# A change to a kernel

A Trainium2 kernel in raw Bass. Each change is traced through the code before it is run; then its result is given, and at the end why.

## The inputs

From the reference program:

~~~python
D_MODEL = 1024
BATCH = 1
SEQ = 512
DEPTH = 2
DEC_BATCH = 8
DEC_SEQ = 8
PAST_LEN = 4096
PAGE_SIZE = 128
N_EVEN = (DEPTH + 1) // 2
N_ODD = DEPTH // 2
MIX_W = D_MODEL
GROUP_W = MIX_W // 2
H_A = 4
DK_A = GROUP_W // H_A
DV_A = GROUP_W // H_A
CONV_W = 4
CHUNK_A = 64
HD_B = 64
H_B = GROUP_W // HD_B
LR_W = 64
LR_A = 64
LR_G = 128
GN_EPS = 64e-5
H_C = 4
DV_C = GROUP_W // H_C
DK_C = DV_C // 2
LR_GK = 16
GLA_NORM = 16.0
CHUNK_C = 16
H_D = 4
DV_D = GROUP_W // H_D
DK_D = DV_D // 2
CHUNK_D = 64
D_FF = ((8 * D_MODEL // 3 + 255) // 256) * 256
N_MOD = 9
EPS = 1e-6
QK_A = H_A * DK_A
V_A = H_A * DV_A
A_WIDTHS = (QK_A, QK_A, V_A, H_A, H_A, V_A)
V_B = H_B * HD_B
B_WIDTHS = (V_B, V_B, V_B, LR_W, LR_A, LR_G)
QK_C = H_C * DK_C
V_C = H_C * DV_C
C_WIDTHS = (QK_C, QK_C, V_C, LR_GK, V_C)
QK_D = H_D * DK_D
V_D = H_D * DV_D
D_WIDTHS = (QK_D, QK_D, V_D, H_D, H_D, V_D)
P_A = sum(A_WIDTHS)
P_B = sum(B_WIDTHS)
P_C = sum(C_WIDTHS)
P_D = sum(D_WIDTHS)
P_EVEN = P_A + P_B
~~~

The reference program's inputs, by name, type and shape:

~~~text
x_prompt: float32 [1, 512, 1024]
x_sample: float32 [8, 8, 1024]
c_prompt: float32 [1, 1024]
c_sample: float32 [8, 1024]
state_xbuf_even: float32 [1, 8, 3, 1024]
state_delta: float32 [1, 8, 4, 128, 128]
state_rwkv: float32 [1, 8, 8, 64, 64]
state_gla: float32 [1, 8, 4, 64, 128]
state_mlstm_c: float32 [1, 8, 4, 64, 128]
state_mlstm_n: float32 [1, 8, 4, 64]
state_mlstm_m: float32 [1, 8, 4]
w_mod: float32 [2, 1024, 9216]
b_mod: float32 [2, 9216]
norm_gain: float32 [2, 3, 1024]
final_gain: float32 [1024]
w_ffn_gate: float32 [2, 2, 1024, 2816]
w_ffn_up: float32 [2, 2, 1024, 2816]
w_ffn_down: float32 [2, 2, 2816, 1024]
w_in_even: float32 [1, 1024, 3848]
w_out_even: float32 [1, 1024, 1024]
conv_w: float32 [1, 4, 1536]
a_log: float32 [1, 4]
dt_bias: float32 [1, 4]
gain_a: float32 [1, 128]
mu_b: float32 [1, 1792]
w0_b: float32 [1, 512]
w_w2: float32 [1, 64, 512]
a0_b: float32 [1, 512]
w_a2: float32 [1, 64, 512]
w_g2: float32 [1, 128, 512]
k_k: float32 [1, 512]
k_a: float32 [1, 512]
r_k: float32 [1, 8, 64]
lnx_gain: float32 [1, 512]
lnx_bias: float32 [1, 512]
w_in_odd: float32 [1, 1024, 3096]
w_out_odd: float32 [1, 1024, 1024]
w_gk2: float32 [1, 16, 256]
b_gk: float32 [1, 256]
gain_c: float32 [1, 128]
b_i: float32 [1, 4]
b_f: float32 [1, 4]
gain_d: float32 [1, 128]
~~~

## The kernel

This version passes the check below. Parts that the changes do not touch are left out, as marked.

~~~python
import concourse.bass as bass
from concourse import mybir
F32 = mybir.dt.float32
F32R = mybir.dt.float32r
ACT = mybir.ActivationFunctionType
ALU = mybir.AluOpType
P = 128
D = 1024
KT = D // P
TP = 512
NSEQ = 8
TS = 8
# ... lines 13 to 53 left out
BASE = ("ident", "ones")
# ... lines 55 to 65 left out
class Modulation:
# ... lines 67 to 95 left out
    def copy(self, act):
        act.wait_ge(self.done, self.steps)
        width = self.per * P
        if self.parts == 2:
            act.activation(self.by_vector.rearrange("p (a n) -> p a n", a=2), two_halves(self.k.psum_pair(3), width), ACT.Copy)\
# ... lines 101 to 103 left out
    def turn(self, pe):
        pe.wait_ge(self.copied, 1)
        for part, bank in enumerate(self.banks):
            for b in range(self.per):
                at = (part * self.per + b) * P
                last = pe.transpose(self.k.psum[bank][:, b * P:(b + 1) * P], self.by_vector[:, at:at + P],
                                    self.k.mask("ident"))
        last.then_inc(self.turned, 1)
    def finish(self, dve):
# ... lines 113 to 115 left out
        for part, bank in enumerate(self.banks):
            first = self.tiles[0] + part * 4 * per
            tiles = slice(first, first + 4 * per)
# ... lines 119 to 142 left out
TAIL_SKEW = {"down": 3, "out": 5}
# ... lines 144 to 151 left out
class Unit:
    def __init__(self, stage, m, sides, nth):
        self.stage, self.kind, self.m, self.sides, self.nth = stage, stage.kind, m, sides, nth
        self.pieces, self.seven = [], None
    def cols(self):
        return slice(self.stage.edges[self.sides[0]], self.stage.edges[self.sides[-1] + 1])
class Stage:
    def __init__(self, kind, sublayer, edges, source=None):
        self.kind, self.sublayer, self.edges, self.source = kind, sublayer, edges, source
        self.units, self.of = [], {}
        n = TILES[kind]
        self.row = [(m + {"up": UP_FIRST, "proj_odd": NARROW}.get(kind, 0)) % n for m in range(n)]
    def earlier(self, u, back):
        at = self.row.index(u.m) - back
        return max(self.of[self.row[at], a].nth for a in u.sides) + 1 if at >= 0 else 0
    def ended(self, back):
        return self.of[self.row[-1 - back], 0].nth + 1
    def sevens(self):
        return [u for u in self.units if u.seven is not None]
    @property
    def first(self):
        return self.units[0].pieces[0][0]
    @property
    def last(self):
        return self.units[-1].pieces[-1][0]
    def side_first(self, a):
        return next(u.pieces[0][0] for u in self.units if a in u.sides)
    def side_last(self, a):
        return [u.pieces[-1][0] for u in self.units if a in u.sides][-1]
def order_of(stage, skewed_head):
    row, both = stage.row, (0, 1)
    if stage.kind in TAIL_SKEW:
        at = len(row) - TAIL_SKEW[stage.kind]
# ... lines 185 to 187 left out
class Piece:
    def __init__(self, u, raw, ready, place, free_behind, nth_split):
        self.u, self.raw, self.ready, self.place = u, raw, ready, place
        self.free_behind, self.nth_split = free_behind, nth_split
        self.width = raw.shape[1] if raw is not None else 0
# ... lines 193 to 196 left out
class SevenProducts:
    def __init__(self, k, s, stage, norm, number):
        self.k, self.stage, self.norm = k, stage, norm
# ... lines 200 to 204 left out
        b11, b21, b12, b22 = (norm.temp[a][:, half] for a in range(2) for half in (lower, upper))
        self.b11, self.b21, self.b12, self.b22 = b11, b21, b12, b22
        self.mixed = {"t3": b22, "t1": b12, "t2": b11, "t4": b21}
        self.high = {"t2": low(10), "t3": low(14), "t1": low(18), "t4": norm.high[1][:, lower]}
        self.low = {"t2": low(12), "t3": low(16), "t1": low(20), "t4": norm.low[1][:, lower]}
        self.order = ("t3", "t1", "t2", "t4")
    def shift(self, act, a, kt, shifted):
        width = self.norm.prompt[a + 1] - self.norm.prompt[a]
        at = self.norm.temp[a][:, kt, 0:width]
        act.activation(at, at, ACT.Identity, bias=self.norm.mod[:, kt, 0:1]).then_inc(shifted, 1)
# ... lines 215 to 233 left out
    which = sublayer // 3 * 2 + sublayer % 3 // 2
# ... lines 235 to 240 left out
class Norm:
    def __init__(self, k, s, number, stage, after, mod):
        self.k, self.stage, self.after, self.mod_of = k, stage, after, mod
        self.even = stage.kind == "proj_even"
        self.summed, self.rooted, self.inverse = (s.sem(f"n{number}_{n}") for n in ("summed", "rooted", "inverse"))
# ... lines 246 to 257 left out
            [low[:, :, 0:e[1]], tiled(k.low_r[:, KT * T:KT * (T + e[2] - e[1])])]
        self.prompt = (0, self.edges[1], TP)
        n = self.in_one = TP - self.edges[1]
        s1 = self.temp[1][:, :, n:].rearrange("p k (s t) -> p k s t", s=NSEQ)
        self.padded, self.samples = s1, s1[:, :, :, PAD:] if self.even else s1
        if self.even:
            self.xbuf_loaded, self.padding, self.last_rows = s.sem("xbuf_loaded"), s.sem("padding"), s.sem("last_rows")
            self.xbuf_stored = s.sem("xbuf_stored")
    def tokens(self, kt, a):
# ... lines 267 to 277 stand in the diff
        act.wait_ge(self.summed, a + 1)
        act.activation(k.square[:, lo:hi], k.psum_pair(2)[:, a, 0:hi - lo], ACT.Sqrt, bias=k.eps[:, 0:1],
                       scale=1.0 / D).then_inc(self.rooted, 1)
        yield
        width = self.prompt[a + 1] - self.prompt[a]
        if a == 1:
            yield
            act.wait_ge(self.scaled[1], 3)
            if self.even:
# ... lines 287 to 295 left out
    def reciprocal(self, dve, a):
        lo, hi = self.edges[a], self.edges[a + 1]
        dve.wait_ge(self.rooted, a + 1)
        dve.reciprocal(self.k.rows[:, lo:hi], self.k.square[:, lo:hi]).then_inc(self.inverse, 1)
# ... lines 300 to 350 left out
class Final:
    def __init__(self, k, s, after):
        self.k, self.after, self.edges = k, after, after.edges
        self.summed, self.rooted, self.inverse, self.scaled, self.stored = (
            s.sem(f"final_{n}") for n in ("summed", "rooted", "inverse", "scaled", "stored"))
    sum_features = Norm.sum_features
    def act(self, act, a):
        k = self.k
        lo, hi = self.edges[a], self.edges[a + 1]
        act.wait_ge(self.summed, a + 1)
        act.activation(k.square[:, lo:hi], k.psum_pair(2)[:, a, 0:hi - lo], ACT.Sqrt, bias=k.eps[:, 0:1],
                       scale=1.0 / D).then_inc(self.rooted, 1)
        yield
    def dve(self, dve, a):
        k = self.k
        lo, hi = self.edges[a], self.edges[a + 1]
        dve.wait_ge(self.rooted, a + 1)
        dve.reciprocal(k.rows[:, lo:hi], k.square[:, lo:hi]).then_inc(self.inverse, 1)
        dve.wait_ge(self.inverse, a + 1)
        yield
        for kt in range(KT):
            at = slice(kt * T + lo, kt * T + hi)
            dve.scalar_tensor_tensor(out=k.big_buf[:, at], in0=k.x[:, at], scalar=k.par("final_gain")[:, kt:kt + 1],
                                     in1=k.rows[:, lo:hi], op0=ALU.mult, op1=ALU.mult).then_inc(self.scaled, 1)
            yield
    def store(self, sp, a):
        lo, hi = self.edges[a], self.edges[a + 1]
        for half in range(2):
            sp.wait_ge(self.scaled, a * KT + (half + 1) * KT // 2)
            tiles = slice(half * KT // 2, (half + 1) * KT // 2)
            sp.dma_start(self.k.io["y_out"][:, tiles, lo:hi],
                         self.k.big_buf[:, 0:KT * T].rearrange("p (k t) -> p k t", t=T)[:, tiles, lo:hi])\
# ... lines 383 to 404 left out
class OddGates:
    def __init__(self, k, s, stage, mod):
        self.k, self.stage, self.mod = k, stage, mod
# ... lines 408 to 414 left out
        self.ig, self.fg, self.m = row(k.big_buf[:, 29 * T:30 * T]), row(spare), row(k.square)
        self.igm = self.floor = self.fg
        small = 6 * D + 2 * T
        self.before, self.m0, self.bound, self.m_last = (
# ... lines 419 to 421 left out
        self.q = Schedule(s, pe=["gk0", "gk1", "cols"],
                          act=["soft_f", "ends_m", "ends_e", "soft_x", "cols"],
                          dve=["gates", "fg", "ig", "clear", "lf0", "lf", "fsum", "lfm", "bound1", "bound2", "igm", "cut_f",
                               "cut_i", "m", "floor", "m_last", "a", "before0", "before", "fm", "w_p", "w_s", "e_p", "e_s",
# ... lines 426 to 443 left out
    def gate_product(self, pe, i):
        did, after = self.q.did, self.q.after
# ... lines 446 to 450 left out
        for a in range(2):
            last = pe.matmul(self.k.psum_pair(3)[:, a, 0:HALF], self.w2[:, i * P:(i + 1) * P],
                             self.narrow[0:16, a * HALF:(a + 1) * HALF], start=True, stop=True)
        last.then_inc(*did("pe", f"gk{i}"))
    def columns(self, pe):
# ... lines 456 to 458 left out
        for c in range(NCH):
            pe.transpose(k.psum[6][:, c * P:(c + 1) * P], self.col_rows[:, c * P:(c + 1) * P], k.mask("ident"))
        for g in range(2):
            last = pe.matmul(k.psum[7][64 * g:64 * g + 64, 0:P], self.col_rows[:, TP:T], k.mask("ident"),
# ... lines 463 to 465 left out
        did, after = self.q.did, self.q.after
# ... lines 467 to 473 left out
        did, after = self.q.did, self.q.after
# ... lines 475 to 478 left out
        did, after = self.q.did, self.q.after
# ... lines 480 to 496 left out
        did, after = self.q.did, self.q.after
# ... lines 498 to 506 left out
        did, after = self.q.did, self.q.after
# ... lines 508 to 528 left out
    def rows_of_m(self, dve):
        k, m = self.k, self.m
        did, after = self.q.did, self.q.after
# ... lines 532 to 539 left out
        dve.memset(self.before[:, 0:1], 0.0).then_inc(*did("dve", "before0"))
        dve.tensor_copy(self.before[:, 1:NCH], m[:, CH - 1:TP - 1:CH]).then_inc(*did("dve", "before"))
        tt(rfm, self.fsum, m, ALU.subtract).then_inc(*did("dve", "fm"))
        w("fm")
        tt(chunked(rw), chunked(rfm), self.before[:, :, None].to_broadcast([4, NCH, CH]), ALU.add)\
# ... lines 545 to 550 left out
    def shifted(self, dve, i):
        dve.wait_ge(*self.q.after("pe", f"gk{i}"))
        dve.tensor_scalar(self.x[:, i * T:(i + 1) * T].rearrange("p (a t) -> p a t", a=2),
                          two_halves(self.k.psum_pair(3), HALF), self.k.par("b_gk")[:, i:i + 1], None, ALU.add)\
            .then_inc(*self.q.did("dve", f"x{i}"))
    def log_decays(self, dve):
        did, after = self.q.did, self.q.after
# ... lines 558 to 574 left out
class MixerConstants:
    def __init__(self, k):
        self.k, self.landed = k, k.nc.alloc_semaphore("constants_landed")
    def load(self, sp, lo, hi):
        sp.dma_start(self.k.consts[:, lo:hi], self.k.io["consts_in"][:, lo:hi]).then_inc(self.landed, 16)
def dense_chain(k, stages, begin=False, final=False, early=None, constants=None):
# ... lines 581 to 594 left out
    first_part, two_sums = k.consts[:, at:at + HALF], k.square.rearrange("p (a t) -> p a t", a=2)
# ... lines 596 to 598 left out
    with nc.cleanup_on_exit():
        s = Phase(nc)
        landed = (early.landed if early else []) + [s.sem(f"w_landed{b}") for b in range(early.count if early else 0, RAW)]
        high_done, low_done, piece_done = (s.sem(n) for n in ("w_high_done", "w_low_done", "piece_done"))
        silu_done, act_done, act_high_done, act_low_done = (
            s.sem(n) for n in ("silu_done", "act_done", "act_high_done", "act_low_done"))
        sample_done, taken, squared, added = (s.sem(n) for n in ("sample_done", "taken", "squared", "added"))
# ... lines 606 to 615 left out
        nth, pieces, loads, ends, sevens = {}, [], [], {}, []
# ... lines 617 to 624 left out
        def add_piece(u, raw_block, ready, lo, hi, extra=None):
            place = extra
            if place is None:
# ... lines 628 to 630 left out
            if extra is not None:
                behind = max(behind, u.stage.units[0].pieces[0][0] - 1)
# ... lines 633 to 635 left out
            u.pieces.append((i, lo, hi))
            pieces.append(Piece(u, raw_block, ready, place, behind, len(splits)))
        def add_again(u, earlier):
            for i, lo, hi in earlier.pieces:
                last_use[pieces[i].place] = len(pieces)
                u.pieces.append((len(pieces), lo, hi))
                pieces.append(Piece(u, None, None, pieces[i].place, None, pieces[i].nth_split))
        for number, stage in enumerate(stages):
            kind = "res" if stage.kind in TAIL_SKEW else stage.kind
            for m, sides in order_of(stage, begin or number > 0):
                u = Unit(stage, m, sides, nth.get(kind, 0))
                nth[kind] = u.nth + 1
                stage.units.append(u)
                again = stage.kind == "up" and sides == (1,)
                earlier = stage.of.get((m, 0))
                for a in sides:
                    stage.of[m, a] = u
# ... lines 653 to 666 left out
                else:
                    for src, lo, hi in sources:
                        load = load_of(src)
                        load.freed = [(low_done, len(splits) + 1)]
                        at = len(pieces) - (stage.units[0].pieces[0][0] if stage.units[0].pieces else len(pieces))
                        skewed = stage.kind == "up" and len(sides) == 1
                        add_piece(u, load.to, load.landed, lo, hi, at if skewed and at >= SPLIT else None)
                ends[u.pieces[-1][0]] = u
        total = len(pieces)
        units = [u for stage in stages for u in stage.units]
        ups = [stage for stage in stages if stage.kind == "up"]
        up_units = [u for stage in ups for u in stage.units]
        in_time = [u for u in up_units if u.m in IN_TIME]
        mods, norms, after_norm = [], {}, {}
        if begin:
            first_mod = Modulation(k, s, 0, [k.arena[:, LOW + b * D:LOW + (b + 1) * D] for b in range(12)],
                                   k.big_buf[:, FT * T:FT * T + 2 * MOD_G], "first", tiles=(0, 2 * KT))
# ... lines 684 to 687 left out
            gate_units = [[u for u in units if u.seven is not None][n] for n in (1, 5)]
        for number, stage in enumerate(stages):
# ... lines 690 to 702 left out
            if number and stages[number - 1].kind in TAIL_SKEW:
# ... lines 704 to 712 left out
        gates_at = (lambda n: odd[0].first + n) if odd else (lambda n: None)
        gating = {m: f for tile, f in ((Z_C, ACT.Silu), (O_D, ACT.Sigmoid)) for m in range(tile, tile + 4)}
        by_act = [u for stage in odd for u in stage.units if u.m in gating]
        by_dve = [u for stage in odd for u in stage.units if u.m not in gating]
        def emptied(engine, stage, m, sides):
            u = max((stage.of[m, a] for a in sides), key=lambda v: v.nth)
# ... lines 719 to 726 left out
        def silu_freed(engine, u):
            before = u.nth if u.nth and up_units[u.nth - 1].seven is not None else u.nth - 1
            if before > 0:
                engine.wait_ge(act_done, before)
        def late_tiles_at():
            plan = {}
            for stage in ups:
                q, end = stage.units[-1].pieces[0][0], stage.last
# ... lines 735 to 740 left out
        for number, stage in enumerate(stages):
# ... lines 742 to 746 left out
            for i, (a, part) in zip(begins, ((a, part) for a in range(2) for part in range(2))):
                shift_at.setdefault(i, []).append((mix, a, part))
            for name, i, j, n in zip(mix.order, mixes, highs, lows):
                mix_at.setdefault(i, []).append((mix, name))
                high_at.setdefault(j, []).append((mix, name))
                low_at.setdefault(n, []).append((mix, name))
        def mod_step_after(stage, i):
            step = i - stage.first - MOD_FIRST
# ... lines 755 to 764 stand in the diff
                pair = k.big_r[:, kt * T + lo:kt * T + hi], k.low_r[:, kt * T + lo:kt * T + hi]
                return pair if kt in IN_TIME else pair[::-1]
            if u.kind == "out":
                return k.low_r[:, kt * T + lo:kt * T + hi], k.low_r[:, (KT + kt) * T + lo:(KT + kt) * T + hi]
            return norms[u.stage].tokens(kt, a)
        def banks(u, piece):
            if u.kind == "up":
                return k.psum_pair(2 * (u.m % 2) + u.pieces.index(piece))
            return k.psum_pair(u.stage.row.index(u.m) % (2 if u.kind in TAIL_SKEW else 3))
        with nc.Block() as block:
            @block.sync
            def _(sp):
# ... lines 777 to 783 left out
                for nth_load, load in enumerate(loads):
# ... lines 785 to 790 left out
                    if begin and u in gate_units and load is u.gate:
# ... lines 792 to 794 left out
                    if u.seven is not None:
                        continue
                    if odd_gates and i == gates_at(4):
                        sp.wait_ge(taken, [v for v in units if v.kind in TAIL_SKEW][-1].nth + 1)
                        odd_gates.load(sp)
                    for stage, mod in mods:
                        if stage is None:
                            continue
                        step = i - stage.first - 4
                        steps = range(0, 1) if step == 0 else range(step, step + 1) if 0 < step < MOD_STEPS else ()
                        for st in steps:
                            if st == 0:
                                sp.wait_ge(piece_done, stage.first)
                            mod.load(sp, st)
                    if even and u.stage is even[0].stage and i == u.stage.first:
                        sp.dma_start(k.xbuf_in, k.io["xbuf_in"].rearrange("p k s t -> p (k s t)"))\
                            .then_inc(even[0].xbuf_loaded, 16)
                for norm in even:
                    sp.wait_ge(norm.last_rows, 2)
                    sp.dma_start(k.io["xbuf_s_out"].rearrange("p k s t -> p (k s t)"), k.xbuf_out)\
                        .then_inc(norm.xbuf_stored, 16)
                    sp.dma_start(k.io["xbuf_p_out"], k.last_rows).then_inc(norm.xbuf_stored, 16)
                    sp.wait_ge(norm.xbuf_stored, 32)
                if constants:
# ... lines 819 to 821 left out
                    sp.wait_ge(piece_done, max(i for i, piece in enumerate(pieces) if piece.place == SPLIT - 1) + 1)
# ... lines 823 to 830 left out
            def _(pool):
                if begin:
# ... lines 833 to 835 left out
                    pool.memset(k.mask("ones"), 1.0).then_inc(base_ready, 1)
                    pool.memset(k.mask("ident"), 1.0).then_inc(base_ready, 1)
                    pool.wait_ge(base_ready, 3)
                    pool.affine_select(out=k.mask("ident"), in_=k.mask("ident"), compare_op=ALU.is_equal, fill=0.0,
                                       base=0, pattern=[[-1, P]], channel_multiplier=1).then_inc(base_ready, 1)
                for number, stage in enumerate(stages):
                    if stage.kind == "up":
                        if number:
                            pool.wait_ge(piece_done, stage.first)
                        for u in stage.sevens():
# ... lines 846 to 852 left out
                                pool.wait_ge(weights_mixed, 4 * n)
                                pool.wait_ge(low_done, pieces[sevens[n - 1].pieces[1][0]].nth_split)
                            pool.tensor_tensor(s3, a11, a21, ALU.subtract).then_inc(weights_mixed, 1)
                            pool.wait_ge(weights_mixed, 4 * n + 1)
                            pool.tensor_tensor(a21, a21, a22, ALU.add).then_inc(weights_mixed, 1)
                            pool.wait_ge(weights_mixed, 4 * n + 2)
                            pool.tensor_tensor(s2, a21, a11, ALU.subtract).then_inc(weights_mixed, 1)
                            pool.wait_ge(weights_mixed, 4 * n + 3)
                            if n:
# ... lines 862 to 874 stand in the diff
                            pool.tensor_tensor(k.rows[:, c], k.rows[:, c], k.square[:, c], ALU.add).then_inc(added, 1)
            @block.tensor
            def _(pe):
                def seven_products(u):
                    n, stage = u.seven, u.stage
                    q0, q1, q2, q3 = (i for i, _, _ in u.pieces)
                    mix, norm = mixing[stage], norms[stage]
                    bank = lambda pair, side: k.psum_pair(mix.pairs[pair])[:, side, 0:HALF]
                    fresh = u is stage.sevens()[0]
# ... lines 884 to 901 left out
                    product(q0, 0, lambda j: norm.tokens(j, 0), bank(0, 0)).then_inc(product_done, 1)
                    if not fresh:
                        pe.wait_ge(part_added, 4 * n - 3)
                    product(q0, 1, lambda j: norm.tokens(KT // 2 + j, 0), bank(1, 0)).then_inc(piece_done, 1)
# ... lines 906 to 911 left out
                    product(q1, 1, mixed("t3"), bank(2, 0)).then_inc(piece_done, 1)
# ... lines 913 to 916 left out
                    product(q2, 1, mixed("t4"), bank(3, 0)).then_inc(piece_done, 1)
                    pe.wait_ge(low_done, pieces[q3].nth_split)
                    product(q3, 0, lambda j: norm.tokens(KT // 2 + j, 1), bank(3, 1)).then_inc(piece_done, 1)
                if begin:
                    pe.wait_ge(cs_ready, 1)
                    for step in range(first_mod.steps):
                        first_mod.products(pe, step)
                        if step == MOD_FIRST_ROWS - 1:
                            pe.wait_ge(base_ready, 4)
                            for a in range(2):
                                norms[stages[0]].sum_features(pe, a, (first_added, KT - 1))
                    first_mod.turn(pe)
                for u in units:
                    stage = u.stage
                    if u.kind == "up" and u.seven is None and stage.earlier(u, 2):
# ... lines 932 to 941 left out
                    if u.seven is not None:
# ... lines 943 to 949 left out
                    if u.kind in TAIL_SKEW and u.m >= 2:
                        pe.wait_ge(taken, max(stage.of[u.m - 2, a].nth for a in u.sides) + 1)
                    if u.kind == "proj_even" and u.m >= 3:
                        pe.wait_ge(staged, max(stage.of[u.m - 3, a].nth for a in u.sides) + 1)
                    if u.kind == "proj_odd" and stage.row.index(u.m) >= 3:
                        emptied(pe, stage, stage.row[stage.row.index(u.m) - 3], u.sides)
                    for piece in u.pieces:
                        i, lo, hi = piece
# ... lines 958 to 960 left out
                        first = lo if u.kind == "down" else 0
                        for kt in range(lo, hi):
                            for a in u.sides:
                                if stage in norms and i == stage.side_first(a):
                                    pe.wait_ge(norms[stage].low_done[a], norms[stage].low_count(a, kt))
                            if u.kind == "down" and u.m == 0:
                                up = up_before[stage]
                                if kt in IN_TIME:
                                    pe.wait_ge(act_low_done, in_time.index(up.of[kt, 0]) + 1)
# ... lines 970 to 973 left out
                            w = slice((kt - first) * P, (kt - first + 1) * P)
                            begins, closes = kt == 0, kt == (FT if u.kind == "down" else KT) - 1
                            x = {a: moving(u, kt, a) for a in u.sides}
                            out = {a: pair[:, a, 0:stage.edges[a + 1] - stage.edges[a]] for a in u.sides}
                            for a in u.sides:
                                pe.matmul(out[a], low[:, w], x[a][0], start=begins, stop=False)
                            for a in u.sides:
                                pe.matmul(out[a], high[:, w], x[a][1], start=False, stop=False)
                            for a in u.sides:
                                last = pe.matmul(out[a], high[:, w], x[a][0], start=False, stop=closes)
                        last.then_inc(piece_done, 1)
                        step = mod_step_after(stage, i)
                        if step is not None:
# ... lines 987 to 997 left out
                                emptied(pe, stage, NARROW, (0, 1))
                            odd_gates.gate_product(pe, i - gates_at(19))
                        if odd_gates and i == gates_at(22):
                            odd_gates.columns(pe)
                        for done_stage, norm in after_norm.items():
                            for a in range(2):
                                if i == min(done_stage.side_last(a) + 1, total - 1):
                                    if i == total - 1 and a == 0:
# ... lines 1006 to 1012 stand in the diff
                pair = banks(u, piece)
                if len(u.sides) == 2:
                    return two_halves(pair, u.stage.edges[1])
                a = u.sides[0]
                return pair[:, a, 0:u.stage.edges[a + 1] - u.stage.edges[a]]
            def shaped(u, v):
                return halves(v) if len(u.sides) == 2 else v
            def background(program):
# ... lines 1021 to 1024 left out
                for done_stage, norm in after_norm.items():
                    consumer = norm.stage if isinstance(norm, Norm) else None
                    for a in range(2):
                        begins = done_stage.side_last(a) + 2
                        ends_at = consumer.side_first(a) if consumer else begins
                        count = 11 if a == 0 else 14
                        waiting.append((begins, ends_at, steps_per_slot(count, ends_at - begins + 1),
                                        program(norm, a)))
                return waiting
            @block.scalar
            def _(act):
                def high(i):
                    piece = pieces[i]
                    if piece.raw is None:
                        return
                    act.wait_ge(*piece.ready)
                    if piece.free_behind >= 0:
                        act.wait_ge(piece_done, piece.free_behind + 1)
                    split_high(act, piece.raw, places[piece.place][0][:, 0:piece.width]).then_inc(high_done, 1)
                def copy_first(u):
# ... lines 1045 to 1048 left out
                    act.activation(first_part, k.psum_pair(mixing[u.stage].pairs[0])[:, 0, 0:HALF], ACT.Copy)\
# ... lines 1050 to 1053 left out
                def mixed_high(mix, name):
                    act.wait_ge(tokens_mixed, mix.split_count(name))
                    if name == "t4":
                        act.wait_ge(piece_done, first_seven[mix.stage])
                    else:
                        act.wait_ge(piece_done, mix.stage.side_first(1) + 2 * HEAD_SKEW["up"])
                    split_high(act, mix.mixed[name], mix.high[name]).then_inc(tokens_high, 1)
                def hidden_high(up, kt):
                    u, (q0, q1, q2, q3) = up.of[kt, 0], (i for i, _, _ in up.units[-1].pieces)
                    act.wait_ge(act_done, max(up.of[kt, a].nth for a in range(2)) + 1)
                    if kt < 10:
                        act.wait_ge(low_done, pieces[q3].nth_split)
                    elif kt < 18:
                        act.wait_ge(piece_done, q1 + 1)
                    else:
                        act.wait_ge(piece_done, q2 + 1)
                    split_high(act, k.big_buf[:, hidden(kt)], k.low_r[:, hidden(kt)]).then_inc(late_high, 1)
                def silu_of(u):
                    act.wait_ge(piece_done, u.pieces[-1][0] + 1)
                    silu_freed(act, u)
                    act.activation(shaped(u, silu[u.nth % 2][:, u.cols()]), product_of(u, u.pieces[0]), ACT.Silu)\
                        .then_inc(silu_done, 1)
                def split_act(u):
                    act.wait_ge(act_done, u.nth + 1)
                    split_high(act, k.rows, k.big_r[:, hidden(u.m)]).then_inc(act_high_done, 1)
# ... lines 1079 to 1087 stand in the diff
                    act.wait_ge(piece_done, u.pieces[-1][0] + 1)
                    c = u.cols()
                    if u.m < 26:
                        if u.m >= STAGES:
                            act.wait_ge(tile_done, u.m - STAGES + 1)
                        else:
                            act.wait_ge(cleared, 1)
                        out = staging[u.m % STAGES][:, PAD + c.start:PAD + c.stop]
                        act.activation(shaped(u, out), product_of(u, u.pieces[0]), ACT.Copy).then_inc(staged, 1)
# ... lines 1097 to 1100 left out
                    ps = k.psum_pair(u.m % 3)[0:n]
# ... lines 1102 to 1107 left out
                def gate_out(u):
                    act.wait_ge(piece_done, u.pieces[-1][0] + 1)
# ... lines 1110 to 1135 left out
                behind = background(lambda norm, a: norm.act(act, a) if norm.after else roots[a])
                for i in range(total + 1):
                    u = ends.get(i - 1)
                    now = pieces[i].u if i < total and pieces[i].u.seven is not None else None
                    q = now.pieces.index((i, 0, KT)) if now else None
                    if u and u.kind == "up":
                        if u.seven is None:
# ... lines 1143 to 1149 left out
                    if u and u.seven is not None:
# ... lines 1151 to 1153 left out
                    if begin and u is gate_units[1]:
# ... lines 1155 to 1157 left out
                    for scheme, a, part in shift_at.get(i, ()):
                        act.wait_ge(scheme.norm.low_done[a], KT + a)
# ... lines 1160 to 1166 left out
                    if u and u.kind in TAIL_SKEW:
                        square(u)
# ... lines 1169 to 1186 left out
            def _(dve):
                def low(i):
                    piece = pieces[i]
                    if piece.raw is None:
# ... lines 1191 to 1194 left out
                def gate_up(u):
                    c = u.cols()
                    dve.wait_ge(silu_done, u.nth + 1)
                    dve.tensor_tensor(shaped(u, k.big_buf[:, u.m * T + c.start:u.m * T + c.stop]),
                                      shaped(u, silu[u.nth % 2][:, c]), product_of(u, u.pieces[1]), ALU.mult)\
                        .then_inc(act_done, 1)
                def two_sides(u, pair):
                    return two_halves(k.psum_pair(mixing[u.stage].pairs[pair]), HALF)
                def add_first(u):
# ... lines 1204 to 1206 left out
                    dve.wait_ge(act_done, u.nth)
# ... lines 1208 to 1215 left out
                def add_third(u):
                    dve.wait_ge(piece_done, u.pieces[3][0] + 1)
                    dve.tensor_tensor(cross, two_sums, two_sides(u, 3), ALU.add).then_inc(part_added, 1)
                def gate_up_sums(u):
                    dve.wait_ge(silu_done, u.nth + 1)
                    if u in in_time and u is not in_time[0]:
# ... lines 1222 to 1237 left out
                def add(u):
# ... lines 1239 to 1242 left out
                    dve.wait_ge(piece_done, u.pieces[-1][0] + 1)
                    if begin and u is stages[1].units[0]:
                        dve.wait_ge(first_gate.finished, 1)
                    if 0 in u.sides:
                        last = dve.scalar_tensor_tensor(out=x[:, 0:e[1]], in0=pair[:, 0, 0:e[1]], scalar=g[:, 0:1],
                                                        in1=x[:, 0:e[1]], op0=ALU.mult, op1=ALU.add)
                    if 1 in u.sides:
# ... lines 1250 to 1257 left out
                        dve.wait_ge(sample_done, sum(1 for v in units if v.kind in TAIL_SKEW and 1 in v.sides
                                                     and v.nth <= u.nth))
# ... lines 1260 to 1296 left out
                def from_stage(u):
                    if 1 not in u.sides or u.m >= 26:
                        return
                    dve.wait_ge(staged, u.nth + 1)
# ... lines 1301 to 1304 left out
                def copy_out(u):
                    dve.wait_ge(piece_done, u.pieces[-1][0] + 1)
# ... lines 1307 to 1339 left out
                behind = background(lambda norm, a: norm.dve(dve, a) if norm.after else scales[a])
                for i in range(total + 1):
                    u = ends.get(i - 1)
                    now = pieces[i].u if i < total and pieces[i].u.seven is not None else None
                    q = now.pieces.index((i, 0, KT)) if now else None
                    if u and u.kind == "up":
                        if u.seven is None:
# ... lines 1347 to 1349 left out
                    if u and u.kind in TAIL_SKEW:
# ... lines 1351 to 1355 left out
                    if u and u.seven is not None:
# ... lines 1357 to 1372 left out
                    for stage in stages:
                        if stage.kind == "proj_even" and i == stage.first:
# ... lines 1375 to 1402 left out
class InverseRoots:
# ... lines 1404 to 1406 left out
        self.units = n * self.per_tile
# ... lines 1408 to 1414 left out
    def constants(self, pool):
# ... lines 1416 to 1422 left out
        pool.affine_select(out=v, in_=v, compare_op=ALU.is_equal, fill=0.0, base=0,
                           pattern=[[-1, self.units], [0, self.width]], channel_multiplier=1).then_inc(self.ready, 1)
# ... lines 1425 to 1445 left out
def prepare_even(k):
# ... lines 1447 to 1455 left out
    rows = k.rows
# ... lines 1457 to 1468 left out
    with nc.cleanup_on_exit():
# ... lines 1470 to 1477 left out
        did, after = q.did, q.after
        loaded, kept, consts_loaded = s.sem("w2_loaded"), s.sem("x_kept"), s.sem("consts_loaded")
        with nc.Block() as block:
# ... lines 1481 to 1493 left out
            def _(act):
# ... lines 1495 to 1499 left out
                for i in range(8):
                    act.activation(sq(i), big(Q_A + i), ACT.Square).then_inc(*did("act", f"square{i}"))
                for i in range(4):
                    act.wait_ge(*after("dve", f"kk_raw{i}"))
                    act.activation(sq(8 + i), hb(NEG_KK + i), ACT.Square).then_inc(*did("act", f"square{8 + i}"))
# ... lines 1505 to 1536 left out
                norm_qk.root(act, k.psum_pair(1), k.eps[:, 0:1], 1.0).then_inc(*did("act", "root_qk"))
                act.wait_ge(*after("pe", "sum11"))
                norm_kk.root(act, k.psum_pair(2), k.eps[:, 0:1], 1.0).then_inc(*did("act", "root_kk"))
            @block.tensor
            def _(pe):
# ... lines 1542 to 1560 left out
                for i in N:
                    pe.wait_ge(*after("act", f"square{i}"))
                    norm, j, pair = (norm_qk, i, 1) if i < 8 else (norm_kk, i - 8, 2)
                    norm.sum_tile(pe, j, k.psum_pair(pair), sq(i)).then_inc(*did("pe", f"sum{i}"))
                for i in N:
                    norm, j, inverse = (norm_qk, i, "inv_qk") if i < 8 else (norm_kk, i - 8, "inv_kk")
# ... lines 1567 to 1573 left out
                    norm.spread_tile(pe, j, spread_pair(i)).then_inc(*did("pe", f"spread{i}"))
# ... lines 1575 to 1685 left out
def even_prompt(k):
# ... lines 1687 to 1701 left out
    S, RS, S0s = new(512), new(256), new(256)
# ... lines 1703 to 1710 left out
    with nc.cleanup_on_exit():
# ... lines 1712 to 1716 left out
        after = lambda e, nm, c: sched.after(e, f"{nm}@{c}")
# ... lines 1718 to 1724 left out
        with nc.Block() as block:
# ... lines 1726 to 1757 left out
            def _(pe):
                def claim(job, c):
                    i = number[f"{job}@{c}"]
                    if i >= 8:
                        earlier, _, of = pe_steps[i - 8].partition("@")
                        engine, step = even_prompt_release(earlier)
                        pe.wait_ge(*after(engine, step, of))
# ... lines 1765 to 2060 left out
            def _(dve):
# ... lines 2062 to 2064 left out
                def from_psum(step, job, c, dst, mask):
                    dve.wait_ge(*after("pe", job, c))
                    tt(v4(dst), v4(bank(job, c)[:, 0:dst.shape[-1]]), bc(mask), ALU.mult).then_inc(*did(step, c))
# ... lines 2068 to 2191 left out
class TokenRoots:
    def __init__(self, k, s, take):
        self.units, self.sample_units = 8 * NCH, 8
# ... lines 2195 to 2201 left out
    def constants(self, pool):
# ... lines 2203 to 2212 left out
        pool.affine_select(out=v, in_=v, compare_op=ALU.is_equal, fill=0.0, base=0,
                           pattern=[[-1, self.units], [0, 64]], channel_multiplier=1).then_inc(self.ready, 1)
# ... lines 2215 to 2280 left out
def even_tail(k):
# ... lines 2282 to 2293 left out
    S, RS, Uw, RVw = take(32 * P), take(4 * NSEQ * 64), take(2048), take(2048)
# ... lines 2295 to 2314 left out
    with nc.cleanup_on_exit():
# ... lines 2316 to 2319 left out
        after = sched.after
        states_in, states_out, loaded, restored = (ph.sem(x) for x in ("states_in", "states_out", "loaded", "restored"))
        bank = lambda job: k.psum[number[job] % 8]
        with nc.Block() as block:
# ... lines 2324 to 2638 left out
            def _(dve):
# ... lines 2640 to 2668 left out
                def delta_state(h):
                    for part, x in enumerate("ab"):
                        of = S[:, h * 1024 + part * 512:h * 1024 + (part + 1) * 512]
                        dve.wait_ge(*after("pool", f"Sg{h}"))
                        dve.wait_ge(*after("pe", f"s{h}{x}"))
                        tt(of, of, bank(f"s{h}{x}"), ALU.add).then_inc(*did(f"S{h}{x}"))
# ... lines 2675 to 2794 left out
                for t in range(4):
                    of = RS[:, t * 512:(t + 1) * 512]
                    dve.wait_ge(*after("pe", f"rs{t}"))
                    tt(of, of, bank(f"rs{t}"), ALU.add).then_inc(*did(f"RS{t}"))
SAMPLE = NCH
ODD_ORDER = (0, 1, 2, 3, SAMPLE)
HALF_WIDTHS = (16, 32, 64)
def odd_orders():
# ... lines 2803 to 2820 left out
    of = lambda i, names: names(ODD_ORDER[i]) if i < len(ODD_ORDER) else []
# ... lines 2822 to 2844 left out
def odd_mixer(k, early, constants):
# ... lines 2846 to 2853 left out
    F, KQ = take(6 * n), take(6 * n)
# ... lines 2855 to 2874 left out
    with nc.cleanup_on_exit():
# ... lines 2876 to 2878 left out
        after = lambda e, nm, c: sched.after(e, f"{nm}@{c}")
# ... lines 2880 to 2888 left out
        with nc.Block() as block:
# ... lines 2890 to 2984 left out
            def _(pe):
# ... lines 2986 to 3049 left out
                def weights(c):
# ... lines 3051 to 3070 left out
                    for x, w in enumerate(HALF_WIDTHS):
                        of = KQ[:, x * 2 * n:(x + 1) * 2 * n].rearrange("p (a t b i) -> p a t b i", a=2, t=2, i=w)
                        for block_at in range(n // (2 * w)):
                            first = 2 * w * block_at
# ... lines 3075 to 3084 left out
                def outputs(c, i):
# ... lines 3086 to 3093 left out
                    if c == SAMPLE:
                        pe.wait_ge(cleared, 2)
                        for job, left, V, width, masked, state in (("co", AT[y], Vc[y], P, QbS, SCs),
                                                                   ("do", DM[y], Vd[y], P + 1, qwS, SDs)):
                            b = claim(job, c)
                            for t in range(2):
# ... lines 3100 to 3102 left out
                                for q in range(NSEQ):
                                    for g in range(2):
                                        of = t * NSEQ + q
# ... lines 3106 to 3177 left out
            def _(act):
# ... lines 3179 to 3215 left out
                def square(c):
# ... lines 3217 to 3243 left out
            def _(dve):
# ... lines 3245 to 3247 left out
                def front(c, i):
# ... lines 3249 to 3266 left out
                    for x, w in enumerate(HALF_WIDTHS):
                        of = lambda v: v[:, x * 2 * n:(x + 1) * 2 * n].rearrange("p (a t b i) -> p a t b i", a=2, t=2, i=w)
                        b4 = lambda v: v.rearrange("p t (b i) -> p t b i", i=2 * w)
                        tt(of(KQ)[:, 0], b4(kk)[:, :, :, 0:w], of(F)[:, 0], ALU.mult).then_inc(*did(f"K{w}", c))
                        tt(of(KQ)[:, 1], b4(q)[:, :, :, w:], of(F)[:, 1], ALU.mult).then_inc(*did(f"Q{w}", c))
# ... lines 3272 to 3312 left out
                def sums(c, i):
                    heads = 2 if c == SAMPLE else 4
                    if c != SAMPLE:
                        for kind, job, state, width, at in (("C", "sc", SC, P, 0), ("D", "sd", SD, P + 1, 2)):
                            dve.wait_ge(*after("pe", job, c))
                            dve.wait_ge(*after("pool", f"e{kind}", c))
                            for t in range(2):
                                of = slice(t * width, (t + 1) * width)
                                stt(out=state[:, of], in0=state[:, of], scalar=ends[i % 2][:, at + t:at + t + 1],
                                    in1=bank(job, c)[:, of], op0=ALU.mult, op1=ALU.add).then_inc(*did(f"S{kind}_{t}", c))
# ... lines 3323 to 3340 left out
                def scaled(c):
                    dve.wait_ge(*after("act", "root", c))
                    dve.reciprocal(s, root).then_inc(*did("is", c))
# ... lines 3344 to 3350 left out
                def sample_states(c):
# ... lines 3352 to 3354 left out
                    for kind, x, state, width, first, count, at in jobs:
                        b = bank(f"s{kind.lower()}{x}", c)
                        dve.wait_ge(*after("pe", f"s{kind.lower()}{x}", c))
                        for q in range(count):
                            of = slice((first + q) * width, (first + q + 1) * width)
# ... lines 3360 to 3394 left out
class Kernel:
# ... lines 3396 to 3407 left out
        self.square = self.consts[:, 3 * D:at]
# ... lines 3409 to 3418 left out
        self.work = sb("work", WORK)
# ... lines 3420 to 3436 left out
        self.rows = sb("rows", T)
# ... lines 3438 to 3444 left out
    def psum_pair(self, b):
        return self.pairs[b]
    def mask(self, name):
        if name in BASE:
            at = BASE.index(name) * P
            return self.base[:, at:at + P]
        at = MASKS.index(name) * P
        return self.masks[:, at:at + P]
# ... lines 3453 to 3495 left out
        for at, lo, n in pieces:
# ... lines 3497 to 3606 left out
~~~

## The check

Each version is built for the chip and then run in the instruction-level simulator with its race detector on. The run must end, and the outputs must be finite and agree with the reference within bounds. A version can fail by a data race, a semaphore race, a deadlock, NaN or inf, wrong values, a read of memory that it has not written, or a refusal by the build. The simulator fills memory that was never written with NaN and refuses most reads of bytes that still belong to an earlier tile.

## Change 1, to the kernel above

~~~diff
--- before.py
+++ after.py
@@ -267,11 +267,15 @@
         return self.high[a][:, kt], self.low[a][:, kt]
     def low_count(self, a, kt):
         return kt + 1 + a
-    def sum_features(self, pe, a, added):
+    def sum_features(self, pe, a, added, squared=None):
         lo, hi = self.edges[a], self.edges[a + 1]
+        out, ones = self.k.psum_pair(2)[:, a, 0:hi - lo], self.k.mask("ones")
         pe.wait_ge(*added)
-        pe.matmul(self.k.psum_pair(2)[:, a, 0:hi - lo], self.k.mask("ones"), self.k.rows[:, lo:hi],
-                  start=True, stop=True).then_inc(self.summed, 1)
+        last = pe.matmul(out, ones, self.k.rows[:, lo:hi], start=True, stop=squared is None)
+        if squared:
+            pe.wait_ge(*squared)
+            last = pe.matmul(out, ones, self.k.square[:, lo:hi], start=False, stop=True)
+        last.then_inc(self.summed, 1)
     def act(self, act, a):
         k = self.k
         lo, hi = self.edges[a], self.edges[a + 1]
@@ -755,10 +759,8 @@
             return step if stage in mod_in and 0 <= step < MOD_STEPS else None
         def mod_end(stage):
             return stage.first + MOD_FIRST + MOD_STEPS - 1
-        def added_count(stage, a):
-            return max(u.nth for u in stage.units if a in u.sides) + 1 - count_of_first(stage)
-        def count_of_first(stage):
-            return sum(1 for u in units if u.kind in TAIL_SKEW and u.m == 0 and u.stage.first <= stage.first)
+        def adds_through(nth):
+            return sum(1 for u in units if u.kind in TAIL_SKEW and 0 < u.m < KT - 1 and u.nth <= nth)
         def moving(u, kt, a):
             lo, hi = u.stage.edges[a], u.stage.edges[a + 1]
             if u.kind == "down":
@@ -862,13 +864,14 @@
                                 pool.wait_ge(low_done, pieces[sevens[n - 1].pieces[3][0]].nth_split)
                             pool.tensor_tensor(mixed_4, a12, s2, ALU.subtract).then_inc(weights_mixed, 1)
                     if stage.kind == "proj_odd":
+                        pool.wait_ge(piece_done, stage.first)
                         odd_gates.constants(pool)
                     if stage.kind in TAIL_SKEW:
                         for u in stage.units:
-                            if u.m == 0:
+                            if u.m in (0, KT - 1):
                                 continue
                             c = u.cols()
-                            n = u.nth - count_of_first(stage)
+                            n = adds_through(u.nth - 1)
                             pool.wait_ge(squared, u.nth + 1)
                             if n:
                                 pool.wait_ge(added, n)
@@ -1006,7 +1009,8 @@
                                         continue
                                     if done_stage.kind == "down":
                                         pe.wait_ge(act_done, up_before[done_stage].ended(0))
-                                    norm.sum_features(pe, a, (added, added_count(done_stage, a)))
+                                    norm.sum_features(pe, a, (added, adds_through(done_stage.of[KT - 2, a].nth)),
+                                                      (squared, done_stage.of[KT - 1, a].nth + 1))
             def halves(v):
                 return v.rearrange("p (a t) -> p a t", a=2)
             def product_of(u, piece):
@@ -1079,9 +1083,8 @@
                 def square(u):
                     c = u.cols()
                     act.wait_ge(taken, u.nth + 1)
-                    before = u.nth - count_of_first(u.stage)
-                    if u.m and before > 0:
-                        act.wait_ge(added, before)
+                    if u.m and adds_through(u.nth - 1):
+                        act.wait_ge(added, adds_through(u.nth - 1))
                     act.activation((k.rows if u.m == 0 else k.square)[:, c], k.x[:, u.m * T + c.start:u.m * T + c.stop],
                                    ACT.Square).then_inc(squared, 1)
                 def to_stage(u):
~~~

### Trace

1. Hunks in order.
 - `Norm.sum_features` gains `squared=None`. With it, two matmuls go into `psum_pair(2)[:, a, 0:hi-lo]`: `rows` first, then `square`. `summed` moves to the last one.
 - `added_count` and `count_of_first` become `adds_through(nth)`.
 - Pool: `wait_ge(piece_done, stage.first)` before `odd_gates.constants`; units with m = 0 and m = 7 are skipped; `n` is recomputed.
 - PE call: the wait on `added` goes through tile 6, plus a `squared` pair for tile 7.
 - `square(u)` on the Scalar engine: its `added` wait is recounted.

2. Unit order. `TAIL_SKEW = {"down": 3, "out": 5}` and `at = len(row) - TAIL_SKEW[...]` give at = 5 for down. The rest of `order_of` is left out. The per-side lookups `of[m, a]` fit both-sided units for m 0 to 4, then 5, 6, 7 on side 0, then 5, 6, 7 on side 1. That is 11 units with nth 0 to 10. `kind = "res"` numbers all out and down stages on one counter, so `u.nth` is global.

3. `adds_through` on that stage, with adding units m = 1..6.
 - nth 0 (m=0): 0. nth 1: 1. nth 4: 4. nth 5 (5, side 0): 5. nth 6 (6, side 0): 6. nth 7 (7, side 0): still 6. nth 8 (5, side 1): 7. nth 9: 8. nth 10: 8.
 - The Pool loop skips `u.m in (0, KT - 1)` and increments `added` once per remaining unit, so 8 per down stage. The two counts agree. A later tail stage in the same chain starts with the earlier stages' adds behind it, and `adds_through` carries them over.

4. Pool first trip: m = 1, n = adds_through(0) = 0, so no `added` wait; `squared >= 2`. Squares are incremented by the Scalar engine alone, once per unit, so 2 means tile 0 is in `rows` and tile 1 in `square`. Middle trip (6, side 0), nth 6: `squared >= 7`, `added >= 5`. Last, nth 9: `squared >= 10`, `added >= 7`. Each add is ordered behind its predecessor.

5. Can the Scalar engine overwrite `square` while Pool reads it? At nth 6 it waits `added >= adds_through(5)` = 5, the add of (5, side 0). At nth 7 it waits 6, the add of (6, side 0), so tile 7's square lands after the last reader of those columns. At nth 8 it writes side-1 columns only. The retained side-0 square of tile 7 lies in `[0:e1]`, which the side-1 units do not touch.

6. Does the tile 7 square survive until TensorE reads it? The next write of those columns on the Scalar engine is `Norm.act` or `Final.act`, which start with `act.wait_ge(self.summed, a + 1)`. `summed` is now on the second matmul, after which both `rows` and `square` have been read. `dve.reciprocal` overwrites `rows` behind `rooted`, itself behind `summed`. Later uses of `square` (`two_sums`, the `OddGates` `m` row) belong to the consumer stage; their exact waits are partly left out, but the side's norm must read its own root out of `square` before that consumer can work. The retained value adds no later lifetime than that root already had.

7. PE waits. Side 0: `added >= adds_through(of[6,0].nth = 6)` = 6, `squared >= of[7,0].nth + 1` = 8. Side 1: `added >= adds_through(9)` = 8, `squared >= 11`. All of side 0's adds m = 1..6 are within the first 6, so `rows` holds tiles 0 to 6 and `square` tile 7. Nothing is counted twice or lost.

8. Can PE be stuck there? The call runs at `min(done_stage.side_last(a) + 1, total - 1)`, after the unit's own pieces were issued. The square needs `taken`, taken from the add, which waits `piece_done` for those same pieces. The Scalar loop runs to `range(total + 1)`, squaring the unit at i = side_last + 1, while `background` begins at `side_last(a) + 2`. No engine needs a side's own `summed` count (`a + 1`) before producing that side's square, so no cycle appears. Pool's adds wait only on `squared` and `added`.

9. PSUM. The pair goes to one bank of `psum_pair(2)`, first with `start=True`, then `start=False, stop=True`. PE issues nothing between them except a wait. The Trainium skill's PSUM page has the first matmul clear the bank's bits and set its own columns, and a later one without the flag add where they are set; the same columns are named by `out`, so it accumulates. Tail units use `% 2`, pairs 0 and 1, so they are not in this bank. The existing `act_done` wait for down still stands before the call.

10. Operands: `ones` as stationary, `square` as moving. `square` is a slice of `consts`, `rows` is `sb("rows", T)`; Pool already adds them together. The declarations of `consts` and `sb` are left out, though nothing printed makes `square` a different type. The first-norm call passes no `squared`, so `stop` is True and the single matmul is as before.

11. The removed Pool wait on the final units. Formerly Pool reached later stages having seen the last unit's square, hence its `taken`, hence `piece_done` through the preceding stage. Up stages after the first have `pool.wait_ge(piece_done, stage.first)` already. `odd_gates.constants` gets the same wait now. Is that weaker? It drops the order behind the last residual add and its square. Those touch `x`, PSUM, the gate, the scratch in `gated` and `square`. The side-1 `sum_features`, which reads `rows` and now `square`, was not ordered before `constants` earlier either. What `constants` writes is left out. Hidden tiles and weights read by the down matmuls are covered, as `piece_done` is raised by those matmuls. Pool has no PE dependent at that point, so the new wait cannot hold up the pieces it waits for.

12. Semaphores: `squared`, `added` and `piece_done` each keep one incrementing engine in the printed code, in order, with monotone waits. `adds_through` is called only where `units` is complete. No printed use of the deleted helpers remains.

13. Weighing: the riskiest new access is TensorE's read of `square`, closed before by `squared >= of[7,a].nth + 1` and after by the `summed` wait in `act`. The remaining doubt is the left-out destination of the odd constants and any left-out waits on `added`. The forecast is that the check will be met.

Verdict before the run: it passes the check (chance of passing: 86 in 100).

### Result

The version passed the check. It also gave the right result on a Trainium2 chip.

## Why change 1 passed

A near version failed with a data race:

~~~text
RaceCondition: Single-core race (core 0)
WRITE(work) without proper synchronization with prior op READ(low_r_51) which is PE instruction #13875, but this WRITE is only synchronized with PE instructions through #13830.
Prior Instruction I-21027 :  PE Matmult out=[dt.float32@banks1_set+512:[[1024, 128], [1, 288]]] in=[dt.float32r@low_r_51_set+8352:[[12672, 128], [1, 288]], dt.float32r@weights_r_50_set+2816:[[6144, 128], [1, 128]]] start_tensor_calc=False stop_tensor_calc=False tile_size=(128, 128) tile_position=(0, 0) 
Current Instruction I-14031 :  PL Memset out=[dt.float32@work_set+20128:[[24736, 128], [1, 576]]] mode=Const constant=1065353216  update:S[gates_filled_12984]++1
~~~

From that version to this one:

~~~diff
--- before.py
+++ after.py
@@ -865,4 +865,5 @@
                             pool.tensor_tensor(mixed_4, a12, s2, ALU.subtract).then_inc(weights_mixed, 1)
                     if stage.kind == "proj_odd":
+                        pool.wait_ge(piece_done, stage.first)
                         odd_gates.constants(pool)
                     if stage.kind in TAIL_SKEW:
~~~

The change takes tile 7 out of Pool's work with `if u.m in (0, KT - 1): continue`. Before, Pool's add for the last tile waited for that tile's `squared`, which follows `taken`. Through it Pool was ordered behind the last residual products before it reached `odd_gates.constants(pool)`. Now Pool's last add there belongs to tile 6, so tile 7's side-1 products may still be running.

The added `pool.wait_ge(piece_done, stage.first)` closes this. Every piece ends in one `piece_done` increment on its last matmul, so the count `stage.first` means that all pieces before the odd projection have finished.

The near version differs by that one line. Its message names a Pool memset of `work` against a PE matmul reading `low_r_51`. Pool was ordered through PE #13830 and the read is #13875, 45 later. The output at `banks1_set+512` fits side 1 of an odd tile, likely the last one, (7, side 1). The deciding rule comes from the message and the code: memory that PE still reads needs a wait reaching that read.

The new reads of `square` are held by `squared` before and `summed` after.

The trace in hindsight. The forecast was right. Step 11 decided it: it listed the order that went with the removed Pool add, noted that hidden tiles were read by the down matmuls, and closed the gap with the `piece_done` wait.

The counts in steps 3, 4, 5 and 7 recount correctly for the down stage: 8 adds, 6 and 8 for side 0, 8 and 11 for side 1.

Step 2 rests on the left-out body of `order_of`. Step 10 partly guesses the type of `square`. Step 11 left open what `constants` writes. The near run answers part of this: it includes a 576-column memset in `work` that overlaps what PE reads as `low_r_51`. The passing run settles the remaining doubts for the checker, and the chip run gave the right result.

To carry over. When an engine's last operation of a stage is moved to another engine, list what its wait also ordered for that engine's next writes, aliased buffers included, and check that a new wait reaches the last reader.
